# A change to a kernel

A Trainium2 kernel in Tile for eight cores. Each change is traced through the code before it is run; then its result is given, and at the end why.

## The inputs

From the reference program:

~~~python
D_MODEL = 1024
BATCH = 1
SEQ = 512
DEPTH = 1
RET_HEADS = 8
RET_DK = 128
RET_DV = 256
RET_CHUNK = 128
ROPE_BASE = 10000.0
CONV_CH = D_MODEL
CONV_WIDTH = 31
D_FF = 2816
LN_EPS = 1e-5
QK_W = RET_HEADS * RET_DK
V_W = RET_HEADS * RET_DV
SPLIT_POINTS = tuple(int(p) for p in np.cumsum([QK_W, QK_W, V_W, V_W, CONV_CH, CONV_CH, D_MODEL]))
IN_W = 2 * QK_W + 2 * V_W + 2 * CONV_CH + 2 * D_MODEL
kernel_name = "hybrid_retention_conformer_macaron_deepnorm"
_first_inputs = setup_float32
_narrow_inputs = setup_float32
~~~

The reference program's inputs, by name, type and shape, before any split over the cores:

~~~text
x: bfloat16 [1, 512, 1024]
ffn1_w_gate: bfloat16 [1, 1024, 2816]
ffn1_w_up: bfloat16 [1, 1024, 2816]
ffn1_w_down: bfloat16 [1, 2816, 1024]
ln1_g: bfloat16 [1, 1024]
ln1_b: bfloat16 [1, 1024]
w_in: bfloat16 [1, 1024, 10240]
b_in: bfloat16 [1, 10240]
ret_gn_g: bfloat16 [1, 2048]
conv_k: bfloat16 [1, 31, 1, 1024]
conv_b: bfloat16 [1, 1024]
conv_ln_g: bfloat16 [1, 1024]
conv_ln_b: bfloat16 [1, 1024]
w_ret_o: bfloat16 [1, 2048, 1024]
w_conv_o: bfloat16 [1, 1024, 1024]
w_out: bfloat16 [1, 1024, 1024]
ln2_g: bfloat16 [1, 1024]
ln2_b: bfloat16 [1, 1024]
ffn2_w_gate: bfloat16 [1, 1024, 2816]
ffn2_w_up: bfloat16 [1, 1024, 2816]
ffn2_w_down: bfloat16 [1, 2816, 1024]
ln3_g: bfloat16 [1, 1024]
ln3_b: bfloat16 [1, 1024]
~~~

## The kernel

This version passes the check below.

~~~python
from contextlib import nullcontext
import numpy as np
import ml_dtypes
import concourse.bass as bass
from concourse import mybir
BF = mybir.dt.bfloat16
F32 = mybir.dt.float32
I32 = mybir.dt.int32
ALU = mybir.AluOpType
ACT = mybir.ActivationFunctionType
ALL = ("core_a", "core_b", "hbm")
GROUPS = [list(range(8))]
S, D, FF, H = 512, 1024, 2816, 8
FL = FF // 8
FT = [(0, 128), (128, 128), (256, 96)]
SH = S // 2
NT = SH // 8
ALPHA = 2.0 ** 0.25
EPS = 1e-5
def input_shard_spec():
    return {
        "ffn1_w_gate": (None, None, ALL),
        "ffn1_w_up": (None, None, ALL),
        "ffn1_w_down": (None, ALL, None),
        "ffn2_w_gate": (None, None, ALL),
        "ffn2_w_up": (None, None, ALL),
        "w_ret_o": (None, ALL, None),
        "ret_gn_g": (None, ALL),
        "conv_k": (None, None, None, ALL),
        "conv_b": (None, ALL),
    }
def _tables():
    bf = ml_dtypes.bfloat16
    half = 64
    freqs = 10000.0 ** (-np.arange(half, dtype=np.float64) / half)
    ang = np.arange(S, dtype=np.float64)[None, :] * freqs[:, None]
    cos = np.concatenate([np.cos(ang), np.cos(ang)], 0)
    sin = np.concatenate([-np.sin(ang), np.sin(ang)], 0)
    cs = np.stack([cos, sin], 1)
    h = np.arange(H, dtype=np.float64)
    logg = np.log(1.0 - np.exp2(-5.0 - h))
    diff = np.arange(S)[None, :] - np.arange(128)[:, None]
    dm = np.where(diff[None] >= 0, np.exp(np.maximum(diff, 0)[None] * logg[:, None, None]), 0.0) * 128 ** -0.5
    ident = np.eye(128)
    quad = (np.arange(128)[:, None] % 32 == np.arange(128)[None, :] % 32).astype(np.float64)
    cst = np.concatenate([ident, quad], 1)
    return cs.astype(bf), dm.astype(bf), cst.astype(bf)
def kernel(tc, ins, outs):
    nc = tc.nc
    cs_np, dm_np, cst_np = _tables()
    cs_d = nc.inline_tensor(cs_np, name="rope_tab")
    dm_d = nc.inline_tensor(dm_np, name="decay_tab")
    cst_d = nc.inline_tensor(cst_np, name="const_tab")
    wp = tc.sbuf_pool(name="wp", bufs=1)
    wpool = wp.__enter__()
    sp_cm = tc.sbuf_pool(name="sp", bufs=1)
    sp = sp_cm.__enter__()
    ps_cm = tc.psum_pool(name="ps", bufs=1)
    ps = ps_cm.__enter__()
    def psum(name="mm"):
        return ps.tile([128, 512], F32, name="mm", tag="mm", bufs=6)
    def aux(shape, dt=F32, name="aux"):
        return ps.tile(shape, dt, name=name, tag="aux", bufs=2)
    def ftile(name, shape=(128, 8, NT), dt=F32):
        return sp.tile(list(shape), dt, name=name, tag="f", bufs=6)
    cst = wpool.tile([128, 256], BF, name="cst")
    nc.scalar.dma_start(out=cst[:], in_=cst_d[:, :])
    ident = cst[:, 0:128]
    i4 = cst[:, 128:160]
    warm = wpool.tile([128, 1], F32, name="warm")
    nc.vector.memset(warm[:], 0.0)
    oneD = wpool.tile([128, 128], BF, name="oneD")
    nc.vector.memset(oneD[:], 1.0 / D)
    dumm = wpool.tile([128, 512], BF, name="dumm")
    nc.vector.memset(dumm[:], 0.0)
    early_cm = tc.sbuf_pool(name="early", bufs=1)
    early = early_cm.__enter__()
    xin = early.tile([128, 4, D], BF, name="xin")
    w1g = early.tile([128, 8, FL], BF, name="w1g")
    w1u = early.tile([128, 8, FL], BF, name="w1u")
    w1d = early.tile([128, 3, D], BF, name="w1d")
    issued = []
    def load(out, in_, window=3):
        d = nc.sync.dma_start(out=out, in_=in_)
        if len(issued) >= window:
            tc.add_manual_dep(d.ins, issued[-window].ins.name,
                              mybir.DependencyInfo(mybir.DependencyClass.Sync, mybir.DependencyReason.DATA), reason="pace")
        issued.append(d)
    def kslice(w, k, n):
        return w[0, k * 128:(k + n) * 128, :].rearrange("(k p) f -> p k f", p=128)
    nc.sync.dma_start(out=xin[:, 0, :], in_=ins["x"][0, 0:128, :])
    nc.scalar.dma_start(out=xin[:, 1, :], in_=ins["x"][0, 128:256, :])
    nc.scalar.activation(warm[:], warm[:], ACT.Silu)
    for k in range(0, 8, 2):
        nc.sync.dma_start(out=w1g[:, k:k + 2, :], in_=kslice(ins["ffn1_w_gate"], k, 2))
        nc.scalar.dma_start(out=w1u[:, k:k + 2, :], in_=kslice(ins["ffn1_w_up"], k, 2))
    for i in range(2, 4):
        nc.sync.dma_start(out=xin[:, i, :], in_=ins["x"][0, i * 128:(i + 1) * 128, :])
    for c, (f0, fn) in enumerate(FT):
        nc.sync.dma_start(out=w1d[0:fn, c, :], in_=ins["ffn1_w_down"][0, f0:f0 + fn, :])
    pid_g = nc.gpsimd.partition_id()
    prow = wpool.tile([128, 128], BF, name="prow")
    nc.vector.memset(prow[:], 0.0)
    names = ["ln1_g", "ln1_b", "ln2_g", "ln2_b", "conv_ln_g", "conv_ln_b"]
    col = {}
    r0 = 0
    for n in names:
        nc.gpsimd.dma_start(out=prow[r0:r0 + 8, :], in_=ins[n][0, :].rearrange("(t c) -> t c", c=128))
        col[n] = r0
        r0 += 8
    b10 = ins["b_in"][0, :].rearrange("(r c) -> r c", c=1024)
    nc.gpsimd.dma_start(out=prow[r0:r0 + 2, :], in_=b10[0:2, bass.ds(pid_g * 128, 128)])
    col["bq"], col["bk"] = r0, r0 + 1
    r0 += 2
    nc.gpsimd.dma_start(out=prow[r0:r0 + 4, :], in_=b10[6:10, bass.ds(pid_g * 128, 128)])
    col["ba"], col["bb"], col["bgr"], col["bgc"] = r0, r0 + 1, r0 + 2, r0 + 3
    r0 += 4
    nc.gpsimd.dma_start(out=prow[r0:r0 + 2, :], in_=ins["ret_gn_g"][0, :].rearrange("(t c) -> t c", c=128))
    col["gn"] = r0
    r0 += 2
    nc.gpsimd.dma_start(out=prow[r0:r0 + 1, :], in_=ins["conv_b"][:, :])
    col["cb"] = r0
    r0 += 1
    krow = wpool.tile([32, 4, 32], BF, name="krow")
    nc.vector.memset(krow[:], 0.0)
    for g in range(8):
        nj = 4 if g < 7 else 3
        nc.gpsimd.dma_start(out=krow[g * 4:g * 4 + 4, 0:nj, :], in_=ins["conv_k"][0, 4 * g:4 * g + nj, 0, :].rearrange("j (c p) -> c j p", p=32))
    pid_s = nc.sync.partition_id()
    W = ins["w_in"][0]
    win = wpool.tile([128, 8, 1280], BF, name="win", tag="win", bufs=1)
    def load_win(dst, off, width):
        for k in range(0, 8, 4):
            load(win[:, k:k + 4, dst:dst + width], W[k * 128:(k + 4) * 128, bass.ds(pid_s * width + off, width)].rearrange("(k p) f -> p k f", p=128))
    OA, OB, OGR, OGC, OQ, OK_, OVG = 0, 128, 256, 384, 512, 640, 768
    load_win(OB, 7168, 128)
    load_win(OA, 6144, 128)
    load_win(OGR, 8192, 128)
    load_win(OGC, 9216, 128)
    load_win(OQ, 0, 128)
    cs = wpool.tile([128, 2, 512], BF, name="cs")
    load(cs[:], cs_d[:, :, :])
    load_win(OK_, 1024, 128)
    bvg = wpool.tile([128, 512], BF, name="bvg")
    nc.gpsimd.dma_start(out=bvg[:, 0:256], in_=ins["b_in"][0:1, bass.ds(pid_g * 256 + 2048, 256)].to_broadcast([128, 256]))
    nc.gpsimd.dma_start(out=bvg[:, 256:512], in_=ins["b_in"][0:1, bass.ds(pid_g * 256 + 4096, 256)].to_broadcast([128, 256]))
    load_win(OVG, 2048, 256)
    load_win(OVG + 256, 4096, 256)
    dm = wpool.tile([128, 512], BF, name="dm")
    load(dm[:], dm_d[bass.ds(pid_s, 1), :, :].rearrange("o p f -> (o p) f"))
    wco = wpool.tile([128, 8, D], BF, name="wco")
    wro = wpool.tile([128, 2, D], BF, name="wro")
    wo = wpool.tile([128, 8, D], BF, name="wo")
    w2g = wpool.tile([128, 8, FL], BF, name="w2g")
    w2u = wpool.tile([128, 8, FL], BF, name="w2u")
    for e in range(2):
        load(wro[:, e, :], ins["w_ret_o"][0, e * 128:(e + 1) * 128, :])
    for k in range(8):
        load(wco[:, k, :], ins["w_conv_o"][0, k * 128:(k + 1) * 128, :])
    for k in range(8):
        load(wo[:, k, :], ins["w_out"][0, k * 128:(k + 1) * 128, :])
    for k in range(0, 8, 2):
        load(w2g[:, k:k + 2, :], kslice(ins["ffn2_w_gate"], k, 2))
        load(w2u[:, k:k + 2, :], kslice(ins["ffn2_w_up"], k, 2))
    box = {}
    def open_block(outs_):
        box["cm"] = tc.collective(replica_groups=GROUPS, shared_outs=outs_, sems=len(outs_))
        box["cc"] = box["cm"].__enter__()
        box["sems"] = list(box["cc"].sems)
    def close_block():
        assert not box["sems"]
        box["cm"].__exit__(None, None, None)
    def exchange(out, src, **kw):
        cc, sem = box["cc"], box["sems"].pop(0)
        inc = cc.remote_dma_broadcast_einops(out, src, remote_sem=sem, **kw)
        cc.wait_inc(sem, inc, acquire=[out])
    def rs(dst, src):
        exchange(dst[:].rearrange("p r (t n) -> p r t n", n=NT), src[:].rearrange("p t (s n) -> p t s n", n=NT), rearrange="R p t S n -> S p R t n")
    RF = -0.3125
    def rsqrt(v, y, t, z, fill=()):
        fill = list(fill) + [lambda: None] * 2
        nc.vector.tensor_scalar(y.bitcast(I32), v.bitcast(I32), -0.5, 1597463007.0, ALU.mult, ALU.add)
        fill[0]()
        nc.vector.tensor_tensor(t, v, y, ALU.mult)
        nc.vector.tensor_tensor(z, t, y, ALU.mult)
        fill[1]()
        nc.vector.scalar_tensor_tensor(t, z, -4.2, z, ALU.add, ALU.mult)
        nc.vector.scalar_tensor_tensor(t, t, 7.0, z, ALU.add, ALU.mult)
        nc.vector.scalar_tensor_tensor(y, t, -7.0, y, ALU.add, ALU.mult)
    BC = [128, 8, NT]
    def ln_pre(src):
        yc = sp.tile([128, 8, NT], BF, name="yc", tag="yc", bufs=2)
        ys = sp.tile([128, 8, NT], BF, name="ys", tag="ys", bufs=2)
        nc.scalar.activation(ys[:], src, ACT.Square)
        nc.vector.tensor_copy(yc[:], src)
        return yc[:], ys[:]
    def ln_mm(yc):
        st = aux([128, 2 * NT], name="st")
        for i in range(2):
            for t in range(8):
                nc.tensor.matmul(st[:, i * NT:(i + 1) * NT], oneD[:], yc[i][:, t, :], start=t == 0, stop=t == 7)
        return st
    def ln_post(src, st, eps, g, b, out):
        w = sp.tile([128, 4, NT], F32, name="lnw", tag="lnw", bufs=2)
        var, y, t, z = (w[:, i] for i in range(4))
        msq = sp.tile([128, NT], F32, name="msq", tag="msq", bufs=2)
        mean = sp.tile([128, NT], F32, name="mean", tag="mean", bufs=2)
        c = ftile("lnc")
        nc.scalar.activation(msq[:], st[:, 0:NT], ACT.Square)
        nc.vector.tensor_copy(mean[:], st[:, 0:NT])
        nc.vector.scalar_tensor_tensor(var, st[:, NT:2 * NT], eps, msq[:], ALU.add, ALU.subtract)
        rsqrt(var, y, t, z, (
            lambda: nc.vector.tensor_tensor(c[:], src, mean[:].unsqueeze(1).to_broadcast(BC), ALU.subtract),
            lambda: nc.vector.tensor_tensor(c[:], c[:], prm[:, col[g]:col[g] + 8].unsqueeze(2).to_broadcast(BC), ALU.mult)))
        nc.vector.scalar_tensor_tensor(c[:], c[:], RF, y.unsqueeze(1).to_broadcast(BC), ALU.mult, ALU.mult)
        nc.vector.tensor_tensor(out, c[:], prm[:, col[b]:col[b] + 8].unsqueeze(2).to_broadcast(BC), ALU.add)
    def split2(src, scale, nm):
        hl = sp.tile([128, 2, 8, NT], BF, name=nm, tag="hl", bufs=4)
        nc.vector.tensor_scalar(hl[:, 0], src, scale, None, ALU.mult)
        nc.vector.scalar_tensor_tensor(hl[:, 1], src, scale, hl[:, 0], ALU.mult, ALU.subtract)
        return hl
    def warm_pe(n):
        for i in range(n):
            p = psum()
            nc.tensor.matmul(p[:, 0:512], oneD[:], dumm[:], start=True, stop=True)
    xT = [early.tile([128, 8, SH], BF, name=f"xT{h}") for h in range(2)]
    def x_transpose(h, tts=range(4)):
        for tt in tts:
            tp = aux([128, 2, SH], BF, name="tp")
            for a in range(2):
                t = 2 * tt + a
                for i in range(2):
                    nc.tensor.transpose(tp[:, a, i * 128:(i + 1) * 128], xin[:, 2 * h + i, t * 128:(t + 1) * 128], ident)
            if tt % 2:
                nc.vector.tensor_copy(xT[h][:, 2 * tt:2 * tt + 2, :], tp[:])
            else:
                nc.scalar.copy(xT[h][:, 2 * tt:2 * tt + 2, :], tp[:])
    def h_evac(pg, pu, fn, out, hv):
        sg = sp.tile([128, SH], BF, name="sg", tag="sg", bufs=3)
        nc.scalar.activation(sg[0:fn, :], pg, ACT.Silu)
        if hv:
            nc.vector.tensor_tensor(out, sg[0:fn, :].rearrange("p (s n) -> p s n", n=NT), pu.rearrange("p (s n) -> p s n", n=NT), ALU.mult)
        else:
            nc.vector.tensor_tensor(out, sg[0:fn, :], pu, ALU.mult)
    h1 = [early.tile([128, 3, SH], BF, name=f"h1{h}") for h in range(2)]
    part = [early.tile([128, 8, SH], BF, name=f"part{h}") for h in range(2)]
    recv = [early.tile([128, 8, SH], BF, name=f"recv{h}") for h in range(2)]
    def ffn_chunk(x, wg, wu, c, out, hv=False):
        f0, fn = FT[c]
        st = {}
        def gate():
            st["p"] = psum()
            for k in range(8):
                nc.tensor.matmul(st["p"][0:fn, 0:SH], wg[:, k, f0:f0 + fn], x[:, k, :], start=k == 0, stop=k == 7)
        def up():
            p = st["p"]
            for k in range(8):
                nc.tensor.matmul(p[0:fn, SH:2 * SH], wu[:, k, f0:f0 + fn], x[:, k, :], start=k == 0, stop=k == 7)
            h_evac(p[0:fn, 0:SH], p[0:fn, SH:2 * SH], fn, out(fn), hv)
        return gate, up
    def down1(h):
        pds = [psum() for op in range(4)]
        def mm(op, a, c):
            f0, fn = FT[c]
            o = 2 * op + a
            nc.tensor.matmul(pds[op][:, a * SH:(a + 1) * SH], w1d[0:fn, c, o * 128:(o + 1) * 128], h1[h][0:fn, c, :], start=c == 0, stop=c == 2)
        for op in range(4):
            for c in range(2):
                mm(op, 0, c)
        for op in range(4):
            pd = pds[op]
            mm(op, 0, 2)
            for c in range(3):
                mm(op, 1, c)
            dst, src = part[h][:, 2 * op:2 * op + 2, :], pd[:].rearrange("p (o f) -> p o f", o=2)
            if op % 2:
                nc.vector.tensor_copy(dst, src)
            else:
                nc.scalar.copy(dst, src)
        rs(recv[h], part[h])
    def sum8(rv, hl=None):
        y = psum()
        if hl is not None:
            for i in range(2):
                nc.tensor.matmul(y[:, 0:SH], ident, hl[:, i].rearrange("p t n -> p (t n)"), start=i == 0, stop=False)
        for r in range(8):
            nc.tensor.matmul(y[:, 0:SH], ident, rv[:, r, :], start=r == 0 and hl is None, stop=r == 7)
        return y[:, 0:SH].rearrange("p (t n) -> p t n", n=NT)
    ms = tc.manual_schedule(engines={mybir.EngineType.PE, mybir.EngineType.Pool, mybir.EngineType.Activation, mybir.EngineType.DVE})
    ms.__enter__()
    x1 = [wpool.tile([128, 8, NT], BF, name=f"x1{h}") for h in range(2)]
    def xg_tile(h):
        return wpool.tile([128, 8, SH], BF, name=f"xg{h}", tag=f"xg{h}", bufs=1)
    xg = [xg_tile(h) for h in range(2)]
    cv = [sp.tile([128, 8, NT], BF, name=f"cv{h}") for h in range(2)]
    cx = [sp.tile([128, 8, NT], BF, name=f"cx{h}") for h in range(2)]
    gv = [sp.tile([128, 8, 2, NT], BF, name=f"gv{h}") for h in range(2)]
    gx = [sp.tile([128, 8, 2, NT], BF, name=f"gx{h}") for h in range(2)]
    rrecv = [sp.tile([128, 8, SH], BF, name=f"rrecv{h}") for h in range(2)]
    open_block([t[:] for t in recv + xg + cx + gx + rrecv[0:1]])
    warm_pe(7)
    x_transpose(0)
    pgu = [[psum(), psum()] for c in range(3)]
    KO = 6
    def a_mm(c, k):
        f0, fn = FT[c]
        nc.tensor.matmul(pgu[c][0][0:fn, 0:SH], w1g[:, k, f0:f0 + fn], xT[0][:, k, :], start=k == 0, stop=k == 7)
        nc.tensor.matmul(pgu[c][1][0:fn, 0:SH], w1u[:, k, f0:f0 + fn], xT[0][:, k, :], start=k == 0, stop=k == 7)
    for k in range(KO):
        for c in range(3):
            a_mm(c, k)
    x_transpose(1, (0, 1))
    for c in range(3):
        f0, fn = FT[c]
        for k in range(KO, 8):
            a_mm(c, k)
        h_evac(pgu[c][0][0:fn, 0:SH], pgu[c][1][0:fn, 0:SH], fn, h1[0][0:fn, c, :], False)
    x_transpose(1, (2, 3))
    def pc(n, i=0):
        return prm[:, col[n] + i:col[n] + i + 1]
    def pch(n, i=0):
        return prmh[:, col[n] + i:col[n] + i + 1]
    down1(0)
    pid_v = nc.vector.partition_id()
    xhl = [split2(xT[0][:, :, bass.ds(pid_v * NT, NT)], 2 * ALPHA, "xhl")]
    def ag(dst, src):
        exchange(dst[:].rearrange("p t (r n) -> p t r n", n=NT), src[:], repeat="R p t n -> S p t R n")
    ch = [ffn_chunk(xT[1], w1g, w1u, c, lambda fn, c=c: h1[1][0:fn, c, :]) for c in range(3)]
    ch[0][0]()
    prm_ps = aux([128, 128], BF, name="prm_ps")
    nc.tensor.transpose(prm_ps[:], prow[:], ident)
    prm = wpool.tile([128, 128], F32, name="prm")
    nc.vector.tensor_copy(prm[:], prm_ps[:])
    prmh = wpool.tile([128, 128], F32, name="prmh")
    nc.vector.tensor_scalar(prmh[:], prm_ps[:], 0.5, None, ALU.mult)
    ch[0][1]()
    kq_ps = aux([128, 32], BF, name="kq_ps")
    nc.tensor.transpose(kq_ps[:], krow[:].rearrange("r j p -> r (j p)"), cst[0:32, 0:32])
    kq = wpool.tile([128, 32], F32, name="kq")
    nc.vector.tensor_scalar(kq[:], kq_ps[:], 0.5, None, ALU.mult)
    kst = wpool.tile([128, 32, 32], BF, name="kst")
    nc.vector.tensor_tensor(kst[:], i4.unsqueeze(1).to_broadcast([128, 32, 32]), kq[:].unsqueeze(2).to_broadcast([128, 32, 32]), ALU.mult)
    ch[1][0]()
    y1 = sum8(recv[0], xhl[0])
    yc = ln_pre(y1)
    ch[1][1]()
    st = ln_mm(yc)
    ln_post(y1, st, 4 * EPS, "ln1_g", "ln1_b", x1[0][:])
    ag(xg[0], x1[0])
    ch[2][0]()
    ch[2][1]()
    down1(1)
    x1hl = [split2(x1[0][:], ALPHA, "x1hl")]
    xhl.append(split2(xT[1][:, :, bass.ds(pid_v * NT, NT)], 2 * ALPHA, "xhl"))
    up = sp.tile([128, 546], BF, name="up")
    nc.vector.memset(up[:, 0:30], 0.0)
    nc.vector.memset(up[:, 286:290], 0.0)
    nc.vector.memset(up[:, 542:546], 0.0)
    UW = SH + 28
    qT = [sp.tile([128, SH], BF, name=f"qT{h}") for h in range(2)]
    kT = [sp.tile([128, SH], BF, name=f"kT{h}") for h in range(2)]
    vg = [sp.tile([128, 256], BF, name=f"vg{i}") for i in range(4)]
    sg_ = [sp.tile([128, 256], BF, name=f"sgv{i}") for i in range(4)]
    grT = [sp.tile([128, 2, SH], BF, name=f"grT{h}") for h in range(2)]
    x2 = [sp.tile([128, 8, NT], BF, name=f"x2{h}") for h in range(2)]
    def proj(h, off):
        p = psum()
        for k in range(8):
            nc.tensor.matmul(p[:, 0:SH], win[:, k, off:off + 128], xg[h][:, k, :], start=k == 0, stop=k == 7)
        return p[:, 0:SH]
    def glu_b(h):
        p = proj(h, OB)
        th = ftile("th", (128, SH))
        nc.scalar.activation(th[:], p, ACT.Tanh, bias=pch("bb"), scale=0.5)
        return th
    def glu_a(h, th):
        p = proj(h, OA)
        a = ftile("a", (128, SH))
        nc.scalar.activation(a[:], p, ACT.Identity, bias=pc("ba"))
        with tc.high_priority():
            nc.vector.scalar_tensor_tensor(up[:, 30 + h * SH:30 + (h + 1) * SH], th[:], 1.0, a[:], ALU.add, ALU.mult)
    def conv_sel(h):
        ucat = sp.tile([128, 4, UW], BF, name="ucat", tag="ucat", bufs=1)
        for c in range(4):
            p = psum()
            for j in range(4):
                nc.tensor.matmul(p[j * 32:(j + 1) * 32, 0:UW], ident[:, c * 32:(c + 1) * 32], up[:, h * SH + j:h * SH + j + UW],
                                 start=True, stop=True, tile_position=(0, j * 32))
            nc.scalar.copy(ucat[:, c, :], p[:, 0:UW])
        return ucat
    def conv(h, ucat):
        p = psum()
        for c in range(4):
            for g in range(8):
                nc.tensor.matmul(p[c * 32:(c + 1) * 32, 0:SH], kst[:, g * 4 + c, :], ucat[:, c, 4 * g:4 * g + SH], start=g == 0, stop=g == 7,
                                 tile_position=(0, c * 32))
        nc.scalar.activation(cv[h][:], p[:, 0:SH].rearrange("p (s n) -> p s n", n=NT), ACT.Identity, bias=pc("cb"))
    def gate(h, i):
        p = proj(h, (OGR, OGC)[i])
        tg = ftile("tg", (128, SH))
        nc.scalar.activation(tg[:], p, ACT.Tanh, bias=pch(("bgr", "bgc")[i]), scale=0.5)
        nc.vector.tensor_scalar(gv[h][:, :, i, :], tg[:].rearrange("p (s n) -> p s n", n=NT), 0.5, 0.5, ALU.mult, ALU.add)
    def conv_x(h):
        exchange(cx[h][:], cv[h][:], rearrange="R p S n -> S p R n")
    def gate_x(h):
        exchange(gx[h][:].rearrange("p r a n -> p r (a n)"), gv[h][:].rearrange("p s a n -> p s (a n)"), rearrange="R p S f -> S p R f")
    def rope(h, off, bn, o):
        p = proj(h, off)
        pb = sp.tile([128, 2, SH], BF, name="pb", tag="pb", bufs=2)
        t2 = sp.tile([128, 2, SH], BF, name="t2", tag="t2", bufs=2)
        b = pc(bn)
        c0 = h * SH
        nc.scalar.activation(pb[:, 0, :], p, ACT.Identity, bias=b)
        nc.scalar.activation(pb[0:64, 1, :], p[64:128, :], ACT.Identity, bias=b[64:128])
        nc.scalar.activation(pb[64:128, 1, :], p[0:64, :], ACT.Identity, bias=b[0:64])
        with tc.high_priority():
            nc.vector.tensor_tensor(t2[:], pb[:], cs[:, :, c0:c0 + SH], ALU.mult)
            nc.vector.tensor_tensor(o[:], t2[:, 0, :], t2[:, 1, :], ALU.add)
    def vgp(i):
        h, il = i // 2, i % 2
        p = psum()
        for k in range(8):
            nc.tensor.matmul(p[:], xg[h][:, k, il * 128:(il + 1) * 128], win[:, k, OVG:OVG + 512], start=k == 0, stop=k == 7)
        nc.vector.tensor_tensor(vg[i][:], p[:, 0:256], bvg[:, 0:256], ALU.add)
        nc.vector.tensor_tensor(sg_[i][:], p[:, 256:512], bvg[:, 256:512], ALU.add)
        nc.scalar.activation(sg_[i][:], sg_[i][:], ACT.Silu)
    def scores(h):
        pT = []
        for j in range(2 * h + 2):
            il0 = max(j - 2 * h, 0)
            w = SH - 128 * il0
            p = psum()
            nc.tensor.matmul(p[:, 0:w], kT[j // 2][:, (j % 2) * 128:(j % 2) * 128 + 128], qT[h][:, il0 * 128:SH], start=True, stop=True)
            d0 = (2 * h + il0 - j) * 128
            t = sp.tile([128, SH], BF, name="pT", tag="pT", bufs=4)
            nc.vector.tensor_tensor(t[:, 0:w], p[:, 0:w], dm[:, d0:d0 + w], ALU.mult)
            pT.append((t, il0))
        return pT
    def retain(h, pT):
        r2 = psum()
        rps = []
        for il in range(2):
            i = 2 * h + il
            p = r2[:, il * 256:(il + 1) * 256]
            for j in range(i + 1):
                t, il0 = pT[j]
                nc.tensor.matmul(p, t[:, (il - il0) * 128:(il - il0 + 1) * 128], vg[j][:, 0:256], start=j == 0, stop=j == i)
            rps.append(p)
        return rps
    def gnorm(h, rps):
        gs = sp.tile([128, 2, 6], F32, name="gn_st", tag="gn_st", bufs=2)
        mv = sp.tile([128, 2, 2], F32, name="gn_mv", tag="gn_mv", bufs=2)
        w = sp.tile([128, 4, 2], F32, name="gn_w", tag="gn_w", bufs=2)
        for il in range(2):
            nc.vector.bn_stats(gs[:, il, :], rps[il])
            nc.vector.bn_aggr(mv[:, il, :], gs[:, il, :])
        nc.vector.tensor_scalar(w[:, 0, :], mv[:, :, 1], EPS, None, ALU.add)
        gr = sp.tile([128, 2, 256], BF, name="gr", tag="gr", bufs=2)
        rn = [sp.tile([128, 256], F32, name="rn", tag="rn", bufs=2) for il in range(2)]
        def center(il):
            nc.vector.scalar_tensor_tensor(rn[il][:], rps[il], mv[:, il, 0:1], sg_[2 * h + il][:], ALU.subtract, ALU.mult)
        rsqrt(w[:, 0, :], w[:, 1, :], w[:, 2, :], w[:, 3, :], (lambda: center(0), lambda: center(1)))
        for il in range(2):
            nc.vector.tensor_scalar(gr[:, il, :], rn[il][:], w[:, 1, il:il + 1], RF, ALU.mult, ALU.mult)
        return gr
    def ret_t(h, gr):
        tp = aux([128, 2, SH], BF, name="tp")
        for e in range(2):
            for il in range(2):
                nc.tensor.transpose(tp[:, e, il * 128:(il + 1) * 128], gr[:, il, e * 128:(e + 1) * 128], ident)
        for e in range(2):
            nc.scalar.activation(grT[h][:, e, :], tp[:, e, :], ACT.Copy, scale=pc("gn", e))
    def ret_part(h):
        rpart = sp.tile([128, 8, SH], BF, name="rpart", tag="rpart", bufs=1)
        for op in range(4):
            p = psum()
            for a in range(2):
                o = 2 * op + a
                for e in range(2):
                    nc.tensor.matmul(p[:, a * SH:(a + 1) * SH], wro[:, e, o * 128:(o + 1) * 128], grT[h][:, e, :], start=e == 0, stop=e == 1)
            dst = rpart[:, 2 * op:2 * op + 2, :]
            src = p[:].rearrange("p (o f) -> p o f", o=2)
            if op == 2 and h == 0:
                nc.vector.tensor_copy(dst, src)
            else:
                nc.scalar.copy(dst, src)
        rs(rrecv[h], rpart)
    def conv_sq(h):
        ys = sp.tile([128, 8, NT], BF, name="ys", tag="ys", bufs=2)
        nc.scalar.activation(ys[:], cx[h][:], ACT.Square)
        return ys
    def conv_st(h, ys):
        return ln_mm((cx[h][:], ys[:]))
    def conv_post(h, st):
        t = ftile("cln")
        ln_post(cx[h][:], st, EPS, "conv_ln_g", "conv_ln_b", t[:])
        return t
    un = sp.tile([128, 8, 2, NT], BF, name="un")
    def conv_out():
        p = psum()
        for o in range(8):
            for k in range(8):
                nc.tensor.matmul(p[:, o * 2 * NT:(o + 1) * 2 * NT], wco[:, k, o * 128:(o + 1) * 128], un[:, k].rearrange("p h n -> p (h n)"),
                                 start=k == 0, stop=k == 7)
        return p[:].rearrange("p (o h n) -> p o h n", o=8, h=2)
    def conv_silu(h, t):
        nc.scalar.activation(un[:, :, h, :], t[:], ACT.Silu)
    def tok_mm(w, x, hl=None):
        p = psum()
        if hl is not None:
            for i in range(2):
                nc.tensor.matmul(p[:, 0:SH], ident, hl[:, i].rearrange("p t n -> p (t n)"), start=i == 0, stop=False)
        for o in range(8):
            for k in range(8):
                nc.tensor.matmul(p[:, o * NT:(o + 1) * NT], w[:, k, o * 128:(o + 1) * 128], x[:, k, :], start=k == 0 and hl is None,
                                 stop=k == 7 and (hl is None or o == 7))
        return p[:, 0:SH].rearrange("p (o n) -> p o n", n=NT)
    def conv_mul(h, p):
        mc = sp.tile([128, 8, NT], F32, name="mc", tag="mc", bufs=2)
        nc.vector.tensor_tensor(mc[:], p[:, :, h, :], gx[h][:, :, 1, :], ALU.mult)
        return mc
    def merge(h, y, mc):
        mr = ftile("mr")
        nc.vector.tensor_tensor(mr[:], y, gx[h][:, :, 0, :], ALU.mult)
        mg = sp.tile([128, 8, NT], BF, name="mg", tag="mg", bufs=2)
        nc.vector.tensor_tensor(mg[:], mr[:], mc[:], ALU.add)
        return mg
    def w_out(h, mg):
        p = tok_mm(wo, mg, x1hl[h])
        return p, ln_pre(p)
    def ln2(h, y2, yc):
        st = ln_mm(yc)
        ln_post(y2, st, EPS, "ln2_g", "ln2_b", x2[h][:])
        ag(xg2[h], x2[h])
    th = glu_b(0); glu_a(0, th)
    rope(0, OQ, "bq", qT[0])
    rope(0, OK_, "bk", kT[0])
    ucat = conv_sel(0)
    y1 = sum8(recv[1], xhl[1])
    yc = ln_pre(y1)
    gate(0, 0)
    st = ln_mm(yc)
    ln_post(y1, st, 4 * EPS, "ln1_g", "ln1_b", x1[1][:])
    ag(xg[1], x1[1])
    gate(0, 1)
    conv(0, ucat)
    conv_x(0)
    gate_x(0)
    early_cm.__exit__(None, None, None)
    late_cm = tc.sbuf_pool(name="late", bufs=1, reuse_waits="tile")
    late = late_cm.__enter__()
    w2d = late.tile([128, 8, 2, D], BF, name="w2d")
    w2e = late.tile([96, 8, D], BF, name="w2e")
    wd = ins["ffn2_w_down"][0]
    for r in range(8):
        for c in range(2):
            load(w2d[:, r, c], wd[r * FL + c * 128:r * FL + c * 128 + 128, :])
        load(w2e[:, r], wd[r * FL + 256:(r + 1) * FL, :])
    vgp(0)
    pT = scores(0)
    vgp(1)
    x1hl.append(split2(x1[1][:], ALPHA, "x1hl"))
    xg2 = [xg_tile(0)]
    th = glu_b(1)
    glu_a(1, th)
    rps = retain(0, pT)
    gr = gnorm(0, rps)
    rope(1, OQ, "bq", qT[1])
    ucat = conv_sel(1)
    ys = conv_sq(0)
    rope(1, OK_, "bk", kT[1])
    conv(1, ucat)
    conv_x(1)
    st = conv_st(0, ys)
    ret_t(0, gr)
    t0 = conv_post(0, st)
    vgp(2)
    conv_silu(0, t0)
    ys = conv_sq(1)
    ret_part(0)
    st = conv_st(1, ys)
    t1 = conv_post(1, st)
    vgp(3)
    conv_silu(1, t1)
    pT = scores(1)
    ysum = sum8(rrecv[0])
    rps = retain(1, pT)
    gr = gnorm(1, rps)
    pco = conv_out()
    gate(1, 0)
    mc0 = conv_mul(0, pco)
    mg0 = merge(0, ysum, mc0)
    ret_t(1, gr)
    gate(1, 1)
    gate_x(1)
    xg2.append(xg_tile(1))
    og_ = wpool.tile([128, 2, 8, 256], BF, name="og", tag="win", bufs=1)
    og = [og_[:, h] for h in range(2)]
    h2 = [sp.tile([128, 8, 3, NT], BF, name=f"h2{h}") for h in range(2)]
    hx = [sp.tile([128, 8, 3, NT], BF, name=f"hx{h}") for h in range(2)]
    close_block()
    open_block([t[:] for t in rrecv[1:2] + xg2 + hx] + og)
    ret_part(1)
    y2a, yca = w_out(0, mg0)
    mc1 = conv_mul(1, pco)
    ysum = sum8(rrecv[1])
    mg1 = merge(1, ysum, mc1)
    st = ln_mm(yca)
    ln_post(y2a, st, EPS, "ln2_g", "ln2_b", x2[0][:])
    ag(xg2[0], x2[0])
    y2b, ycb = w_out(1, mg1)
    st = ln_mm(ycb)
    ln_post(y2b, st, EPS, "ln2_g", "ln2_b", x2[1][:])
    ag(xg2[1], x2[1])
    warm_pe(6)
    g3 = wpool.tile([128, 2, 256], BF, name="g3")
    for q in range(4):
        for i, n in enumerate(("ln3_g", "ln3_b")):
            nc.sync.dma_start(out=g3[q * 32:q * 32 + 32, i, :], in_=ins[n][0:1, q * 256:q * 256 + 256].to_broadcast([32, 256]))
    for h in range(2):
        nc.vector.memset(h2[h][96:128, :, 2, :], 0.0)
    def hx_x(h):
        exchange(hx[h][:].rearrange("p r c n -> p r (c n)"), h2[h][:].rearrange("p s c n -> p s (c n)"), rearrange="R p S f -> S p R f")
    zI = wpool.tile([128, 384], BF, name="zI")
    nc.vector.memset(zI[:], 0.0)
    nc.vector.tensor_copy(zI[:, 128:256], ident)
    def resid(h, hl):
        py = psum()
        for i in range(2):
            for t in range(8):
                q, a = t // 2, t % 2
                nc.tensor.matmul(py[q * 32:q * 32 + 32, 0:256], hl[:, i, t, :], zI[:, 128 - a * 128:384 - a * 128], start=i == 0 and a == 0,
                                 stop=False, tile_position=(0, q * 32))
        return py
    eps4 = wpool.tile([128, 1], F32, name="eps4")
    nc.vector.memset(eps4[:], 4 * EPS)
    quad = wpool.tile([128, 128], F32, name="quad")
    nc.vector.tensor_scalar(quad[:], cst[:, 128:256], 1.0 / D, None, ALU.mult)
    def down2(h, py, mid=None):
        for r in range(8):
            if r == 3 and mid is not None:
                mid()
            for c in range(3):
                for q in range(4):
                    lhs = hx[h][:, r, c, :] if c < 2 else hx[h][0:96, r, c, :]
                    rhs = w2d[:, r, c, q * 256:q * 256 + 256] if c < 2 else w2e[:, r, q * 256:q * 256 + 256]
                    nc.tensor.matmul(py[q * 32:q * 32 + 32, 0:256], lhs, rhs, start=False, stop=(r == 7 and c == 2),
                                     tile_position=(0, q * 32))
        return py[:, 0:256]
    def ln3_a(h, py):
        w = sp.tile([128, 2], F32, name="w3", tag="w3", bufs=2)
        sq = ftile("sq3", (128, 256))
        nc.scalar.activation(sq[:], py, ACT.Square, accum_out=w[:, 1:2])
        nc.vector.reduce_sum(w[:, 0:1], py, axis=mybir.AxisListType.X)
        return w
    def ln3_b(h, py, w):
        pst = aux([128, 2], name="pst")
        nc.tensor.matmul(pst[:], quad[:], w[:], start=True, stop=True)
        v = sp.tile([128, 4], F32, name="v3", tag="v3", bufs=2)
        mean = sp.tile([128, 1], F32, name="mean3", tag="mean3", bufs=2)
        yn = ftile("yn", (128, 256))
        nc.vector.tensor_copy(mean[:], pst[:, 0:1])
        nc.vector.scalar_tensor_tensor(v[:, 0:1], mean[:], mean[:], pst[:, 1:2], ALU.mult, ALU.subtract)
        nc.scalar.activation(v[:, 1:2], v[:, 0:1], ACT.Sqrt, bias=eps4[:], scale=-1.0)
        nc.vector.scalar_tensor_tensor(yn[:], py, mean[:], g3[:, 0, :], ALU.subtract, ALU.mult)
        nc.vector.reciprocal(v[:, 2:3], v[:, 1:2])
        yo = sp.tile([128, 256], BF, name="yo", tag="yo", bufs=2)
        nc.vector.scalar_tensor_tensor(yo[:], yn[:], v[:, 2:3], g3[:, 1, :], ALU.mult, ALU.add)
        exchange(og[h], yo[:], repeat="R p f -> S p R f")
        for q in range(4):
            eng = nc.sync if q % 2 or h == 0 else nc.scalar
            eng.dma_start(out=outs[0][0, h * SH:(h + 1) * SH, q * 256:(q + 1) * 256].rearrange("(r n) f -> n r f", n=NT), in_=og[h][q * 32:q * 32 + 32])
    ch = [ffn_chunk(xg2[0], w2g, w2u, c, lambda fn, c=c: h2[0][0:fn, :, c, :], True) for c in range(3)]
    x2hl = [split2(x2[h][:], 2 * ALPHA, "x2hl") for h in range(2)]
    for c in range(3):
        ch[c][0](); ch[c][1]()
    hx_x(0)
    py0 = resid(0, x2hl[0])
    ch = [ffn_chunk(xg2[1], w2g, w2u, c, lambda fn, c=c: h2[1][0:fn, :, c, :], True) for c in range(3)]
    for c in range(3):
        ch[c][0](); ch[c][1]()
    hx_x(1)
    nc.scalar.activation(warm[:], warm[:], ACT.Sqrt)
    py1 = resid(1, x2hl[1])
    py0 = down2(0, py0)
    w0 = ln3_a(0, py0)
    py1 = down2(1, py1, lambda: ln3_b(0, py0, w0))
    ln3_b(1, py1, ln3_a(1, py1))
    close_block()
    ms.__exit__(None, None, None)
    late_cm.__exit__(None, None, None)
    ps_cm.__exit__(None, None, None)
    sp_cm.__exit__(None, None, None)
    wp.__exit__(None, None, None)
~~~

## The check

Each version is built for the chip and then run in the instruction-level simulator with its race detector on. The run must end, and the outputs must be finite and agree with the reference within bounds. A version can fail by a data race, a semaphore race, a deadlock, NaN or inf, wrong values, a read of memory that it has not written, or a refusal by the build. The simulator fills memory that was never written with NaN and refuses most reads of bytes that still belong to an earlier tile. Tile gives a tile its slot at its first write; tiles of one tag take their slots in the order in which the code first writes them, while other ready work may be reordered; a deadlock over slots is found when the kernel is built.

## Change 1, to the kernel above

~~~diff
--- before.py
+++ after.py
@@ -36,20 +36,23 @@
     ang = np.arange(S, dtype=np.float64)[None, :] * freqs[:, None]
     cos = np.concatenate([np.cos(ang), np.cos(ang)], 0)
     sin = np.concatenate([-np.sin(ang), np.sin(ang)], 0)
-    cs = np.stack([cos, sin], 1)
     h = np.arange(H, dtype=np.float64)
     logg = np.log(1.0 - np.exp2(-5.0 - h))
-    diff = np.arange(S)[None, :] - np.arange(128)[:, None]
-    dm = np.where(diff[None] >= 0, np.exp(np.maximum(diff, 0)[None] * logg[:, None, None]), 0.0) * 128 ** -0.5
+    dec = np.exp((np.arange(S, dtype=np.float64) - S // 2)[None, :] * logg[:, None])
+    rope = np.stack([cos, sin], 1)[None]
+    csq = rope * dec[:, None, None, :] * 128 ** -0.5
+    csk = rope / dec[:, None, None, :]
     ident = np.eye(128)
-    quad = (np.arange(128)[:, None] % 32 == np.arange(128)[None, :] % 32).astype(np.float64)
-    cst = np.concatenate([ident, quad], 1)
-    return cs.astype(bf), dm.astype(bf), cst.astype(bf)
+    p = np.arange(128)
+    quad = (p[:, None] % 32 == p[None, :] % 32).astype(np.float64)
+    tri = (p[None, :] >= p[:, None]).astype(np.float64)
+    cst = np.concatenate([ident, quad, tri, np.ones((128, 128))], 1)
+    return csq.astype(bf), csk.astype(bf), cst.astype(bf)
 def kernel(tc, ins, outs):
     nc = tc.nc
-    cs_np, dm_np, cst_np = _tables()
-    cs_d = nc.inline_tensor(cs_np, name="rope_tab")
-    dm_d = nc.inline_tensor(dm_np, name="decay_tab")
+    csq_np, csk_np, cst_np = _tables()
+    csq_d = nc.inline_tensor(csq_np, name="ropeq_tab")
+    csk_d = nc.inline_tensor(csk_np, name="ropek_tab")
     cst_d = nc.inline_tensor(cst_np, name="const_tab")
     wp = tc.sbuf_pool(name="wp", bufs=1)
     wpool = wp.__enter__()
@@ -63,10 +66,11 @@
         return ps.tile(shape, dt, name=name, tag="aux", bufs=2)
     def ftile(name, shape=(128, 8, NT), dt=F32):
         return sp.tile(list(shape), dt, name=name, tag="f", bufs=6)
-    cst = wpool.tile([128, 256], BF, name="cst")
-    nc.scalar.dma_start(out=cst[:], in_=cst_d[:, :])
+    cst = wpool.tile([128, 512], BF, name="cst")
+    nc.scalar.dma_start(out=cst[:, 0:128], in_=cst_d[:, 0:128])
     ident = cst[:, 0:128]
     i4 = cst[:, 128:160]
+    mask = cst[:, 256:512]
     warm = wpool.tile([128, 1], F32, name="warm")
     nc.vector.memset(warm[:], 0.0)
     oneD = wpool.tile([128, 128], BF, name="oneD")
@@ -139,15 +143,16 @@
     load_win(OGC, 9216, 128)
     load_win(OQ, 0, 128)
     cs = wpool.tile([128, 2, 512], BF, name="cs")
-    load(cs[:], cs_d[:, :, :])
+    load(cs[:], csq_d[bass.ds(pid_s, 1), :, :, :].rearrange("o p a f -> (o p) a f"))
+    load(cst[:, 128:512], cst_d[:, 128:512])
     load_win(OK_, 1024, 128)
+    ck = wpool.tile([128, 2, 512], BF, name="ck")
+    load(ck[:], csk_d[bass.ds(pid_s, 1), :, :, :].rearrange("o p a f -> (o p) a f"))
     bvg = wpool.tile([128, 512], BF, name="bvg")
     nc.gpsimd.dma_start(out=bvg[:, 0:256], in_=ins["b_in"][0:1, bass.ds(pid_g * 256 + 2048, 256)].to_broadcast([128, 256]))
     nc.gpsimd.dma_start(out=bvg[:, 256:512], in_=ins["b_in"][0:1, bass.ds(pid_g * 256 + 4096, 256)].to_broadcast([128, 256]))
     load_win(OVG, 2048, 256)
     load_win(OVG + 256, 4096, 256)
-    dm = wpool.tile([128, 512], BF, name="dm")
-    load(dm[:], dm_d[bass.ds(pid_s, 1), :, :].rearrange("o p f -> (o p) f"))
     wco = wpool.tile([128, 8, D], BF, name="wco")
     wro = wpool.tile([128, 2, D], BF, name="wro")
     wo = wpool.tile([128, 8, D], BF, name="wo")
@@ -178,15 +183,22 @@
         exchange(dst[:].rearrange("p r (t n) -> p r t n", n=NT), src[:].rearrange("p t (s n) -> p t s n", n=NT), rearrange="R p t S n -> S p R t n")
     RF = -0.3125
     def rsqrt(v, y, t, z, fill=()):
-        fill = list(fill) + [lambda: None] * 2
+        fill = list(fill)
+        def pad():
+            if fill:
+                fill.pop(0)()
         nc.vector.tensor_scalar(y.bitcast(I32), v.bitcast(I32), -0.5, 1597463007.0, ALU.mult, ALU.add)
-        fill[0]()
+        pad()
         nc.vector.tensor_tensor(t, v, y, ALU.mult)
         nc.vector.tensor_tensor(z, t, y, ALU.mult)
-        fill[1]()
+        pad()
         nc.vector.scalar_tensor_tensor(t, z, -4.2, z, ALU.add, ALU.mult)
+        pad()
         nc.vector.scalar_tensor_tensor(t, t, 7.0, z, ALU.add, ALU.mult)
+        pad()
         nc.vector.scalar_tensor_tensor(y, t, -7.0, y, ALU.add, ALU.mult)
+        while fill:
+            pad()
     BC = [128, 8, NT]
     def ln_pre(src):
         yc = sp.tile([128, 8, NT], BF, name="yc", tag="yc", bufs=2)
@@ -200,19 +212,21 @@
             for t in range(8):
                 nc.tensor.matmul(st[:, i * NT:(i + 1) * NT], oneD[:], yc[i][:, t, :], start=t == 0, stop=t == 7)
         return st
-    def ln_post(src, st, eps, g, b, out):
+    def ln_post(src, st, eps, g=None, b=None, out=None, fill=()):
         w = sp.tile([128, 4, NT], F32, name="lnw", tag="lnw", bufs=2)
         var, y, t, z = (w[:, i] for i in range(4))
         msq = sp.tile([128, NT], F32, name="msq", tag="msq", bufs=2)
-        mean = sp.tile([128, NT], F32, name="mean", tag="mean", bufs=2)
         c = ftile("lnc")
         nc.scalar.activation(msq[:], st[:, 0:NT], ACT.Square)
-        nc.vector.tensor_copy(mean[:], st[:, 0:NT])
+        mean = sp.tile([128, NT], F32, name="mean", tag="mean", bufs=2)
+        nc.scalar.copy(mean[:], st[:, 0:NT])
         nc.vector.scalar_tensor_tensor(var, st[:, NT:2 * NT], eps, msq[:], ALU.add, ALU.subtract)
         rsqrt(var, y, t, z, (
             lambda: nc.vector.tensor_tensor(c[:], src, mean[:].unsqueeze(1).to_broadcast(BC), ALU.subtract),
-            lambda: nc.vector.tensor_tensor(c[:], c[:], prm[:, col[g]:col[g] + 8].unsqueeze(2).to_broadcast(BC), ALU.mult)))
+            lambda: nc.vector.tensor_tensor(c[:], c[:], prm[:, col[g]:col[g] + 8].unsqueeze(2).to_broadcast(BC), ALU.mult) if g else None) + tuple(fill))
         nc.vector.scalar_tensor_tensor(c[:], c[:], RF, y.unsqueeze(1).to_broadcast(BC), ALU.mult, ALU.mult)
+        if not g:
+            return c
         nc.vector.tensor_tensor(out, c[:], prm[:, col[b]:col[b] + 8].unsqueeze(2).to_broadcast(BC), ALU.add)
     def split2(src, scale, nm):
         hl = sp.tile([128, 2, 8, NT], BF, name=nm, tag="hl", bufs=4)
@@ -404,7 +418,7 @@
         exchange(cx[h][:], cv[h][:], rearrange="R p S n -> S p R n")
     def gate_x(h):
         exchange(gx[h][:].rearrange("p r a n -> p r (a n)"), gv[h][:].rearrange("p s a n -> p s (a n)"), rearrange="R p S f -> S p R f")
-    def rope(h, off, bn, o):
+    def rope(h, off, bn, o, tab):
         p = proj(h, off)
         pb = sp.tile([128, 2, SH], BF, name="pb", tag="pb", bufs=2)
         t2 = sp.tile([128, 2, SH], BF, name="t2", tag="t2", bufs=2)
@@ -414,7 +428,7 @@
         nc.scalar.activation(pb[0:64, 1, :], p[64:128, :], ACT.Identity, bias=b[64:128])
         nc.scalar.activation(pb[64:128, 1, :], p[0:64, :], ACT.Identity, bias=b[0:64])
         with tc.high_priority():
-            nc.vector.tensor_tensor(t2[:], pb[:], cs[:, :, c0:c0 + SH], ALU.mult)
+            nc.vector.tensor_tensor(t2[:], pb[:], tab[:, :, c0:c0 + SH], ALU.mult)
             nc.vector.tensor_tensor(o[:], t2[:, 0, :], t2[:, 1, :], ALU.add)
     def vgp(i):
         h, il = i // 2, i % 2
@@ -423,6 +437,7 @@
             nc.tensor.matmul(p[:], xg[h][:, k, il * 128:(il + 1) * 128], win[:, k, OVG:OVG + 512], start=k == 0, stop=k == 7)
         nc.vector.tensor_tensor(vg[i][:], p[:, 0:256], bvg[:, 0:256], ALU.add)
         nc.vector.tensor_tensor(sg_[i][:], p[:, 256:512], bvg[:, 256:512], ALU.add)
+    def vg_silu(i):
         nc.scalar.activation(sg_[i][:], sg_[i][:], ACT.Silu)
     def scores(h):
         pT = []
@@ -431,9 +446,11 @@
             w = SH - 128 * il0
             p = psum()
             nc.tensor.matmul(p[:, 0:w], kT[j // 2][:, (j % 2) * 128:(j % 2) * 128 + 128], qT[h][:, il0 * 128:SH], start=True, stop=True)
-            d0 = (2 * h + il0 - j) * 128
             t = sp.tile([128, SH], BF, name="pT", tag="pT", bufs=4)
-            nc.vector.tensor_tensor(t[:, 0:w], p[:, 0:w], dm[:, d0:d0 + w], ALU.mult)
+            if j < 2 * h:
+                nc.scalar.copy(t[:, 0:w], p[:, 0:w])
+            else:
+                nc.vector.tensor_tensor(t[:, 0:w], p[:, 0:w], mask[:, 0:w], ALU.mult)
             pT.append((t, il0))
         return pT
     def retain(h, pT):
@@ -447,7 +464,7 @@
                 nc.tensor.matmul(p, t[:, (il - il0) * 128:(il - il0 + 1) * 128], vg[j][:, 0:256], start=j == 0, stop=j == i)
             rps.append(p)
         return rps
-    def gnorm(h, rps):
+    def gnorm(h, rps, fill=()):
         gs = sp.tile([128, 2, 6], F32, name="gn_st", tag="gn_st", bufs=2)
         mv = sp.tile([128, 2, 2], F32, name="gn_mv", tag="gn_mv", bufs=2)
         w = sp.tile([128, 4, 2], F32, name="gn_w", tag="gn_w", bufs=2)
@@ -459,7 +476,7 @@
         rn = [sp.tile([128, 256], F32, name="rn", tag="rn", bufs=2) for il in range(2)]
         def center(il):
             nc.vector.scalar_tensor_tensor(rn[il][:], rps[il], mv[:, il, 0:1], sg_[2 * h + il][:], ALU.subtract, ALU.mult)
-        rsqrt(w[:, 0, :], w[:, 1, :], w[:, 2, :], w[:, 3, :], (lambda: center(0), lambda: center(1)))
+        rsqrt(w[:, 0, :], w[:, 1, :], w[:, 2, :], w[:, 3, :], (lambda: center(0), lambda: center(1)) + tuple(fill))
         for il in range(2):
             nc.vector.tensor_scalar(gr[:, il, :], rn[il][:], w[:, 1, il:il + 1], RF, ALU.mult, ALU.mult)
         return gr
@@ -480,7 +497,7 @@
                     nc.tensor.matmul(p[:, a * SH:(a + 1) * SH], wro[:, e, o * 128:(o + 1) * 128], grT[h][:, e, :], start=e == 0, stop=e == 1)
             dst = rpart[:, 2 * op:2 * op + 2, :]
             src = p[:].rearrange("p (o f) -> p o f", o=2)
-            if op == 2 and h == 0:
+            if op % 2 and h == 1:
                 nc.vector.tensor_copy(dst, src)
             else:
                 nc.scalar.copy(dst, src)
@@ -491,11 +508,12 @@
         return ys
     def conv_st(h, ys):
         return ln_mm((cx[h][:], ys[:]))
+    un = sp.tile([128, 8, 2, NT], BF, name="un")
     def conv_post(h, st):
-        t = ftile("cln")
-        ln_post(cx[h][:], st, EPS, "conv_ln_g", "conv_ln_b", t[:])
-        return t
-    un = sp.tile([128, 8, 2, NT], BF, name="un")
+        return ln_post(cx[h][:], st, EPS)
+    def conv_silu(h, t):
+        for i in range(8):
+            nc.scalar.activation(un[:, i, h, :], t[:, i, :], ACT.Silu, bias=pc("conv_ln_b", i), scale=pc("conv_ln_g", i))
     def conv_out():
         p = psum()
         for o in range(8):
@@ -503,8 +521,6 @@
                 nc.tensor.matmul(p[:, o * 2 * NT:(o + 1) * 2 * NT], wco[:, k, o * 128:(o + 1) * 128], un[:, k].rearrange("p h n -> p (h n)"),
                                  start=k == 0, stop=k == 7)
         return p[:].rearrange("p (o h n) -> p o h n", o=8, h=2)
-    def conv_silu(h, t):
-        nc.scalar.activation(un[:, :, h, :], t[:], ACT.Silu)
     def tok_mm(w, x, hl=None):
         p = psum()
         if hl is not None:
@@ -515,15 +531,15 @@
                 nc.tensor.matmul(p[:, o * NT:(o + 1) * NT], w[:, k, o * 128:(o + 1) * 128], x[:, k, :], start=k == 0 and hl is None,
                                  stop=k == 7 and (hl is None or o == 7))
         return p[:, 0:SH].rearrange("p (o n) -> p o n", n=NT)
+    mr = [sp.tile([128, 8, NT], F32, name=f"mr{h}") for h in range(2)]
+    mc = [sp.tile([128, 8, NT], F32, name=f"mc{h}") for h in range(2)]
+    def ret_mul(h, y):
+        nc.vector.tensor_tensor(mr[h][:], y, gx[h][:, :, 0, :], ALU.mult)
     def conv_mul(h, p):
-        mc = sp.tile([128, 8, NT], F32, name="mc", tag="mc", bufs=2)
-        nc.vector.tensor_tensor(mc[:], p[:, :, h, :], gx[h][:, :, 1, :], ALU.mult)
-        return mc
-    def merge(h, y, mc):
-        mr = ftile("mr")
-        nc.vector.tensor_tensor(mr[:], y, gx[h][:, :, 0, :], ALU.mult)
+        nc.vector.tensor_tensor(mc[h][:], p[:, :, h, :], gx[h][:, :, 1, :], ALU.mult)
+    def merge(h):
         mg = sp.tile([128, 8, NT], BF, name="mg", tag="mg", bufs=2)
-        nc.vector.tensor_tensor(mg[:], mr[:], mc[:], ALU.add)
+        nc.vector.tensor_tensor(mg[:], mr[h][:], mc[h][:], ALU.add)
         return mg
     def w_out(h, mg):
         p = tok_mm(wo, mg, x1hl[h])
@@ -533,8 +549,8 @@
         ln_post(y2, st, EPS, "ln2_g", "ln2_b", x2[h][:])
         ag(xg2[h], x2[h])
     th = glu_b(0); glu_a(0, th)
-    rope(0, OQ, "bq", qT[0])
-    rope(0, OK_, "bk", kT[0])
+    rope(0, OQ, "bq", qT[0], cs)
+    rope(0, OK_, "bk", kT[0], ck)
     ucat = conv_sel(0)
     y1 = sum8(recv[1], xhl[1])
     yc = ln_pre(y1)
@@ -558,38 +574,43 @@
         load(w2e[:, r], wd[r * FL + 256:(r + 1) * FL, :])
     vgp(0)
     pT = scores(0)
+    vg_silu(0)
     vgp(1)
+    vg_silu(1)
     x1hl.append(split2(x1[1][:], ALPHA, "x1hl"))
     xg2 = [xg_tile(0)]
     th = glu_b(1)
     glu_a(1, th)
     rps = retain(0, pT)
     gr = gnorm(0, rps)
-    rope(1, OQ, "bq", qT[1])
+    rope(1, OQ, "bq", qT[1], cs)
     ucat = conv_sel(1)
     ys = conv_sq(0)
-    rope(1, OK_, "bk", kT[1])
+    rope(1, OK_, "bk", kT[1], ck)
     conv(1, ucat)
     conv_x(1)
     st = conv_st(0, ys)
     ret_t(0, gr)
     t0 = conv_post(0, st)
+    ys = conv_sq(1)
     vgp(2)
     conv_silu(0, t0)
-    ys = conv_sq(1)
     ret_part(0)
+    vg_silu(2)
     st = conv_st(1, ys)
     t1 = conv_post(1, st)
     vgp(3)
+    pT = scores(1)
     conv_silu(1, t1)
-    pT = scores(1)
+    vg_silu(3)
     ysum = sum8(rrecv[0])
+    ret_mul(0, ysum)
     rps = retain(1, pT)
+    pco = conv_out()
     gr = gnorm(1, rps)
-    pco = conv_out()
     gate(1, 0)
-    mc0 = conv_mul(0, pco)
-    mg0 = merge(0, ysum, mc0)
+    conv_mul(0, pco)
+    mg0 = merge(0)
     ret_t(1, gr)
     gate(1, 1)
     gate_x(1)
@@ -599,20 +620,17 @@
     h2 = [sp.tile([128, 8, 3, NT], BF, name=f"h2{h}") for h in range(2)]
     hx = [sp.tile([128, 8, 3, NT], BF, name=f"hx{h}") for h in range(2)]
     close_block()
-    open_block([t[:] for t in rrecv[1:2] + xg2 + hx] + og)
+    open_block([t[:] for t in rrecv[1:2] + xg2 + hx] + [o[e * 64:e * 64 + 64] for o in og for e in range(2)])
+    y2a, yca = w_out(0, mg0)
     ret_part(1)
-    y2a, yca = w_out(0, mg0)
-    mc1 = conv_mul(1, pco)
-    ysum = sum8(rrecv[1])
-    mg1 = merge(1, ysum, mc1)
     st = ln_mm(yca)
     ln_post(y2a, st, EPS, "ln2_g", "ln2_b", x2[0][:])
     ag(xg2[0], x2[0])
-    y2b, ycb = w_out(1, mg1)
-    st = ln_mm(ycb)
-    ln_post(y2b, st, EPS, "ln2_g", "ln2_b", x2[1][:])
-    ag(xg2[1], x2[1])
-    warm_pe(6)
+    conv_mul(1, pco)
+    warm_pe(5)
+    ysum = sum8(rrecv[1])
+    ret_mul(1, ysum)
+    mg1 = merge(1)
     g3 = wpool.tile([128, 2, 256], BF, name="g3")
     for q in range(4):
         for i, n in enumerate(("ln3_g", "ln3_b")):
@@ -666,14 +684,22 @@
         nc.vector.reciprocal(v[:, 2:3], v[:, 1:2])
         yo = sp.tile([128, 256], BF, name="yo", tag="yo", bufs=2)
         nc.vector.scalar_tensor_tensor(yo[:], yn[:], v[:, 2:3], g3[:, 1, :], ALU.mult, ALU.add)
-        exchange(og[h], yo[:], repeat="R p f -> S p R f")
+        for e in range(2):
+            exchange(og[h][e * 64:e * 64 + 64], yo[e * 64:e * 64 + 64], repeat="R p f -> S p R f")
         for q in range(4):
             eng = nc.sync if q % 2 or h == 0 else nc.scalar
             eng.dma_start(out=outs[0][0, h * SH:(h + 1) * SH, q * 256:(q + 1) * 256].rearrange("(r n) f -> n r f", n=NT), in_=og[h][q * 32:q * 32 + 32])
     ch = [ffn_chunk(xg2[0], w2g, w2u, c, lambda fn, c=c: h2[0][0:fn, :, c, :], True) for c in range(3)]
-    x2hl = [split2(x2[h][:], 2 * ALPHA, "x2hl") for h in range(2)]
-    for c in range(3):
+    x2hl = [split2(x2[0][:], 2 * ALPHA, "x2hl")]
+    ch[0][0]()
+    y2b, ycb = w_out(1, mg1)
+    ch[0][1]()
+    st = ln_mm(ycb)
+    ln_post(y2b, st, EPS, "ln2_g", "ln2_b", x2[1][:])
+    ag(xg2[1], x2[1])
+    for c in range(1, 3):
         ch[c][0](); ch[c][1]()
+    x2hl.append(split2(x2[1][:], 2 * ALPHA, "x2hl"))
     hx_x(0)
     py0 = resid(0, x2hl[0])
     ch = [ffn_chunk(xg2[1], w2g, w2u, c, lambda fn, c=c: h2[1][0:fn, :, c, :], True) for c in range(3)]
~~~

### Trace

1. Hunks in order.
 - `_tables`: the decay moves into two rope tables `csq`, `csk` [8,128,2,512]; `cst` becomes [128,512].
 - `cst` grows from 256 to 512 columns, and its load is split 0:128 / 128:512. `dm` (512 BF) goes and `ck` [128,2,512] BF comes.
 - `rsqrt` takes more fillers; `ln_post` has optional g/b and copies `mean` on ACT.
 - `rope` takes a table; `vg_silu` is split out; `scores` masks or copies.
 - `ret_part` changes copy engines; `conv_silu` becomes eight activations.
 - `mr`, `mc` become four fixed F32 tiles in `sp`; tag "mc" (bufs=2) goes and `mr` leaves tag "f".
 - The second half is reordered; `og` is exchanged in halves; block 2 has more outs.

2. Table shapes. `np.stack([cos, sin], 1)[None]` is [1,128,2,512] and `dec[:, None, None, :]` is [8,1,1,512], so the product is [8,128,2,512]. A slice `bass.ds(pid_s, 1)` rearranged to "(o p) a f" is [128,2,512], as `cs` and `ck` are.

3. Does the factored decay keep the values? q carries exp((n-256)·logg)·128^-0.5 and k carries exp(-(m-256)·logg). The product is exp((n-m)·logg)·128^-0.5, the old `dm`. For head 0, logg = -0.0317, so a factor spans about e^8.1 to e^-8.1, which bf16 holds with its usual relative error. Masked entries reach about e^4 and are multiplied by 0, so nothing overflows.

4. Mask cases. `mask = cst[:, 256:512]` is tri then ones. For h=0: j=0 has w=256, tri on the diagonal block then ones; j=1 has il0=1, w=128, tri alone. For h=1: j=0 and j=1 are below `2 * h`, full copies; j=2 has w=256; j=3 has w=128. `tri` is 1 where query ≥ key, with keys on partitions. This agrees with the old mask.

5. Who writes `cst[:, 128:512]` before its reads? `load(cst[:, 128:512], cst_d[:, 128:512])` does. Its readers are `i4` in `kst`, `mask` and `quad`, all later in the text, so Tile orders them. `ident` and `cst[0:32, 0:32]` lie in the first DMA's columns.

6. `rsqrt` fillers: filler 1 writes c, filler 2 scales it or returns None when `g` is None. y is final before `c[:], RF, y`. With no g, c goes to `conv_silu`, where `scale=pc("conv_ln_g", i)` and `bias=pc("conv_ln_b", i)` are [128,1] F32 operands. Per the Trainium skill's ScalarE page, scale and bias may be per-partition pointers, and out = func(scale·in+bias). silu(g·c+b) is the old value.

7. Semaphores. Block 1 outs: recv 2, xg 2, cx 2, gx 2, rrecv 1 = 9; exchanges: rs 2, ag 2, conv_x 2, gate_x 2, ret_part(0) 1 = 9. Block 2 outs: rrecv 1, xg2 2, hx 2, og 2×2 = 9; exchanges: ret_part(1), ag 2, hx_x 2, and two per `ln3_b`, 4 = 9. `assert not box["sems"]` holds.

8. Does a slot wait on a later read?
 - "mm" (6): `ret_part(1)` needs slots with `pco` and `y2a` live, leaving four. `ch[0][0]()` holds one while `w_out(1)` takes one.
 - "aux" (2): `st` and `tp` are the peak at `ret_t(0)`.
 - "hl" (4): the fifth, `x2hl[0]`, takes the slot of `xhl[0]`, read in `sum8(recv[0], ...)`; the sixth takes that of `xhl[1]`.
 - "pT" (4): `retain(0, pT)` precedes `scores(1)`.
 - "ys" (2): `conv_st(0, ys)` precedes the second `conv_sq`.
 No cycle.

9. Moved reads. `vg_silu(2)` and `vg_silu(3)` precede `gnorm(1, rps)`. `ret_mul(1, ysum)` and `conv_mul(1, pco)` follow `gate_x(1)`. `gate(1, 1)`, the last read of `win` and `xg[1]`, precedes the open of block 2, whose outs take those slots. `x2hl[1]` follows the `ln_post` that writes `x2[1]`.

10. Halves of og: rows e·64 to e·64+64 are received under their own acquire; each output DMA reads 32 rows inside one half.

11. Space. Growth is cst +512, ck +2048, dm -1024, mr/mc +4096-2048: +3584 bytes per partition. The kernel is full enough to need a total.
 wpool: cst 1024, warm 32, oneD 256, dumm 1024, prow 256, krow 256, win 20480 (og shares it), cs 2048, ck 2048, bvg 1024, wco 16384, wro 4096, wo 16384, w2g and w2u 11264, x1 1024, xg 8192, prm and prmh 1024, kq 128, kst 2048, g3 1024, zI 768, eps4 32, quad 512. Sum 91328.

12. sp: f 6144, yc and ys 2048, lnw 1024, msq and mean 512, hl 4096, sg 1536, cv and cx 2048, gv and gx 4096, rrecv 8192, up 1120, qT and kT 2048, vg and sgv 4096, grT 2048, x2 1024, ucat 2272, pb and t2 4096, pT 2048, gn tiles 256, gr 2048, rn 2048, rpart 4096, un 1024, mr and mc 4096, mg 1024, h2 and hx 6144, w3/v3/mean3 192, yo 1024. Sum 70400.

13. early: xin 8192, w1g and w1u 11264, w1d 6144, xT 8192, h1 3072, part 8192, recv 8192 = 53248. late: w2d 32768 + w2e 16384 = 49152, so early sets the peak.
 Total with early: 91328 + 70400 + 53248 = 214976 bytes. The skill's SBUF page gives 224 KiB active less a 16 KiB scratch, about 208 KiB = 212992. The excess is 1984 bytes. The earlier version totals 211392, 1600 below the limit, which agrees with its passing.

14. Could sp tiles used only after `early_cm.__exit__` lie in early's bytes? `sp` opens before `early` and closes after it, and mr/mc have tags of their own, so no printed line lets them share. How the builder lays out pools is not printed; this is the remaining doubt.

15. Weighing: values, masks, slots and semaphore counts close. The only fault found is the space sum, met at build time before any instruction runs. The expectation is a refusal for lack of SBUF. If the builder packs pools more loosely than the sum assumes, the version should pass, with the halved og exchange as its riskiest access, closed by `acquire=[out]`.

Verdict before the run: the build refuses it (chance of passing: 42 in 100).

### Result

The version was refused by the build.

~~~text
ValueError: Not enough space for pool "early" with 52 kb per partition, max_allocated=0 in MemoryType.SB. There was 49.90625 kb per partition left
Pool allocated at kernel.py:96
~~~

## Trying a fix

Steps 11 to 13 found this: pool "early" asks 52 kb (53248 bytes), but wp and sp leave 49.90625 kb (51104), so 2144 are missing, 160 more than step 13 summed. Only `h2`, 3072 bytes first written in block 2, need move to `late`, which has 4096 bytes below early's size.

~~~diff
--- before.py
+++ after.py
@@ -618,5 +618,5 @@
     og_ = wpool.tile([128, 2, 8, 256], BF, name="og", tag="win", bufs=1)
     og = [og_[:, h] for h in range(2)]
-    h2 = [sp.tile([128, 8, 3, NT], BF, name=f"h2{h}") for h in range(2)]
+    h2 = [late.tile([128, 8, 3, NT], BF, name=f"h2{h}") for h in range(2)]
     hx = [sp.tile([128, 8, 3, NT], BF, name=f"hx{h}") for h in range(2)]
     close_block()
~~~

sp shrinks by 3072 bytes, so 54176 are left for early's 53248, and late grows from 49152 to 52224, which also fits. The new risk is that `h2` reuses early's bytes, perhaps those of `recv`; its first writes come after block 1 closes, long after `sum8(recv[1], xhl[1])`, and Tile orders them. Semaphore counts are unchanged. A fault hidden behind the refusal, in the reordered second half or the halved `og`, remains possible. Chance of passing: 77 in 100.

The patched version passed the check.

The run confirms that moving `h2` to `late` makes the pools fit and that the check then passes; the patched version was not run on a chip. The patch cures the fault for the check and keeps the whole change. It gives up separate bytes for `h2`, whose first writes may wait for earlier tiles there. Whether they overlap `recv` stays unshown. About 928 bytes remain beside `early`.

## Why change 1 failed

Pools that are open together must fit in SBUF side by side. `wp` and `sp` stay open while `early` is entered, so the buffers of each tag in them count against it, even those first written after `early` closes. The rule is the build's space check; the sizes come from the code. Before the change 1440 bytes were to spare, and the growth of 3584 used them up.

On a chip. The build refuses this version, so no program exists and nothing reaches a chip.

The trace in hindsight. The forecast of a refusal was right, and steps 11 to 13 decided it. The tile sums 91328, 70400 and 53248 recount correctly.

Step 13 took 212992 as the exact limit. The build had 160 bytes fewer free, and the printed lines do not show where they go. So "1600 below the limit" becomes 1440.

Step 15 says "packs pools more loosely than the sum assumes, the version should pass"; looser packing needs more space, so it could not have let it pass.

Step 14 left the pool layout as a doubt. The refusal settles it: no sharing made room for `early`.

Step 8 gives the sixth "hl" tile the slot of `xhl[1]`, which no printed line shows. The second tile of that tag in the code's order is `x1hl[0]`, so a rotation of the slots would give the sixth tile that slot instead. Its last read, in `w_out(0, mg0)`, also comes earlier in the code, so the finding of no cycle stands. The other checks of the trace were put to the test by the patched version, which passed.

To carry over. When a change adds tiles to pools that stay open while another pool is entered, add up all the simultaneously open pools in bytes, with tag buffers counted. A net growth of 3.5 KiB is enough to overrun a nearly full SBUF.
